# A change to a kernel

A Trainium2 kernel in raw Bass. Each change is traced through the code before it is run; then its result is given, and at the end why.

## The inputs

From the reference program:

~~~python
D_MODEL = 1024
BATCH = 1
SEQ = 256
DEPTH = 1
N_MOD = 6
EPS = 1e-6
GM_CHUNK = 128
GM_HEAD = 128
GM_GROUPS = D_MODEL // GM_HEAD
GM_WIDTH = GM_GROUPS * GM_HEAD
SSM_INNER = 2 * D_MODEL
SSM_HEAD_DIM = 64
SSM_HEADS = SSM_INNER // SSM_HEAD_DIM
SSM_GROUPS = 8
SSM_STATE = 128
SSM_CONV = 4
SSM_CHUNK = 128
CONV_DIM = SSM_INNER + 2 * SSM_GROUPS * SSM_STATE
D_FF = 4 * D_MODEL
IN_SIZES = (GM_WIDTH, GM_WIDTH, SSM_INNER, CONV_DIM, SSM_HEADS, D_MODEL, D_MODEL)
IN_WIDTH = sum(IN_SIZES)
DEPTH_2 = 2
N_MIXERS = 3
D_FF_2 = 2816
LN_EPS = 1e-5
DEEPNORM_ALPHA = (2 * DEPTH_2) ** 0.25
DEEPNORM_BETA = (8 * DEPTH_2) ** -0.25
A_HEADS = 8
A_HEAD_DIM = D_MODEL // A_HEADS
MOBA_BLOCK = 256
MOBA_TOPK = 3
MOBA_Q_CHUNK = 32
REL_BUCKETS = 32
REL_MAX_EXACT = REL_BUCKETS // 2
REL_MAX_DIST = 128
POOL_WINDOWS = (2, 4, 8, 16)
POOL_GROUP = D_MODEL // len(POOL_WINDOWS)
C_HEADS = 4
C_HEAD_DIM = D_MODEL // C_HEADS
C_CONV = 4
C_CHUNK = 64
_drawn_inputs = setup_inputs
def setup_inputs(seed=0):
    out = dict(first_inputs(seed))
    for name, value in second_inputs(seed + 1).items():
        if name != "x":
            out[name + "_2"] = value
    return out
def setup_inputs(seed=0):
    import zlib
    import numpy as np
    out = dict(_drawn_inputs(seed))
    spreads = {}
    factors = {'b_mod': 3.4,
     'gm_norm_w': 22.004,
     'gm_bs': 4.761,
     'conv_b': 8.0,
     'd_skip': 6.682,
     'ssm_norm_w': 6.571,
     'rel_bias_2': 4.799}
    for name, (base, spread) in spreads.items():
        noise = np.random.default_rng([zlib.crc32(name.encode()), seed]).standard_normal(out[name].shape)
        drawn = base * np.exp(spread * noise) if base else spread * noise
        out[name] = jnp.asarray(drawn.astype(out[name].dtype))
    for name, factor in factors.items():
        out[name] = (out[name] * factor).astype(out[name].dtype)
    return out
~~~

## The kernel

This version passes the check below. Parts that the changes do not touch are left out, as marked.

~~~python
import concourse.bass as bass
from concourse import mybir
from contextlib import ExitStack
F32 = mybir.dt.float32
F32R = mybir.dt.float32r
ACT = mybir.ActivationFunctionType
ALU = mybir.AluOpType
AX = mybir.AxisListType
P = 128
T = 256
TT = T // P
D = 1024
# ... lines 13 to 27 left out
SSM_GROUPS = 8
CONV = 4
WINDOWS = (2, 4, 8, 16)
MASKED = -1e30
# ... lines 32 to 47 left out
def with_mod(panels):
    rows = []
    for n, panel in enumerate(panels):
# ... lines 51 to 79 left out
INDEX = {s[0]: n for n, s in enumerate(STAGES)}
# ... lines 81 to 96 left out
AT = {panel: n for n, panel in enumerate(DENSE)}
MOD_ORDER = [j for name, j, p in PLAN if name == "mod" and p == 0]
def previous_groups():
    holder, before_it = {}, {}
    for stage, g, p in DENSE:
        if p == 0:
            for h, bank in enumerate(PLAN_BANKS[stage, g]):
                before_it[stage, g, h] = holder.get(bank)
            for h, bank in enumerate(PLAN_BANKS[stage, g]):
# ... lines 106 to 115 left out
PAIRS = 2 * SSM_GROUPS
# ... lines 117 to 129 left out
def two_blocks(nc, panels, x_in, c_in, cols_in, heads_in, ws_in, bs_in, wdt_in, rel_in, onehot_in, inv_in,
               skew, out):
    ctx = ExitStack()
    with ctx:
        def sb(name, shape, dt=F32, stack=ctx):
            return stack.enter_context(nc.sbuf_tensor(name, shape, dt))
# ... lines 136 to 143 left out
        ident_r = sb("ident_r", [P, P], F32R)
        never = sb("never", [P, P], F32R)
# ... lines 146 to 151 left out
        phase = ExitStack()
        H = sb("H", [P, KD, 2, T], F32R, phase)
# ... lines 154 to 156 left out
        z_t = sb("z_t", [P, 16, T], F32, phase)
        gate_a = sb("gate_a", [P, KD, T], F32, phase)
# ... lines 159 to 163 left out
        gate_b = sb("gate_b", [P, KD, T], F32, phase)
# ... lines 165 to 171 left out
        MX = sb("MX", [P, KD, 2, T], F32R, phase)
# ... lines 173 to 177 left out
        rel = sb("rel", [33, HEADS], F32, early)
        onehot = sb("onehot", [33, BIAS_COLS], F32, early)
        wdt = sb("wdt", [P, KD, 32], F32, early)
        sb("over_xbc1", [P, 4 * T - KD - HEADS - BIAS_COLS - 32 * KD], F32, early)
        mod_row = sb("mod_row", [P, 4 * CHUNK], F32, early)
        sb("over_xbc4", [P, 4, T], F32, early)
        ws = sb("ws", [P, KD, P], F32, early)
        sb("over_xbc6", [P, 4, T], F32, early)
        bs = sb("bs", [33, KD * P], F32, early)
        early.close()
        xbc = sb("xbc", [P, 32, T], F32, phase)
        tri = sb("tri", [P, P], F32, phase)
        heads = sb("heads", [P, 2, 32], F32, phase)
        c_r = sb("c_r", [P, KD, COPY], F32, phase)
        cb = sb("cb", [P, 2, 3 * P], F32, phase)
        wdt_r = sb("wdt_r", [P, KD, 2, 32], F32R, phase)
        dtv = sb("dtv", [P, 5, TT, 32], F32, phase)
# ... lines 195 to 200 stand in the diff
        yb_stack.close()
        second = ExitStack()
        sb("H_again", [P, KD, 2, T], F32, second)
        near = sb("near", [P, HEADS, T], F32, second)
        mlp = ExitStack()
        HH = sb("HH", [P, 32, 2, T], F32R, mlp)
        mlp.close()
        attn = ExitStack()
        qk = sb("qk", [P, 16, T], F32, attn)
        AO = sb("AO", [P, KD, 2, T], F32R, attn)
        v_tok = sb("v_tok", [P, TT, D], F32, attn)
        probs = sb("probs", [P, 4, 3 * P], F32, attn)
        probs_t = sb("probs_t", [P, 4, 3 * P], F32, attn)
        sm = sb("sm", [P, HEADS, 8], F32, attn)
        attn.close()
        pooling = ExitStack()
        PG = sb("PG", [P, KD, 2, T], F32R, pooling)
# ... lines 218 to 225 left out
        second.close()
        banks = ctx.enter_context(nc.psum_tensor("banks", [P, 2 * BANKS, CHUNK], F32))
        def sem(name):
            return ctx.enter_context(nc.semaphore(name))
        loaded = [sem(f"panel_loaded_{r}") for r in range(RAW)]
        panel_hi, panel_lo, half_used = sem("panel_hi"), sem("panel_lo"), sem("half_used")
        taken, activated = sem("banks_taken"), sem("activated")
        operand_hi, operand_lo = sem("operand_hi"), sem("operand_lo")
        first_bank_done = sem("first_bank_done")
        half_taken = {name: sem(f"{name}_taken") for name in GROUP_ORDER}
        bank_done, bank_x = sem("bank_done"), sem("bank_x")
        act_step = sem("act_step")
        vec_step = sem("vec_step")
        S = {n: sem(n) for n in (
            "x_loaded params_loaded c_loaded late_loaded consts_ready c_silu c_zero "
            "v_folded x_folded rel_hi rel_split v_log mod_used mod_summed mod_rowed mod_turned mod_taken ws_loaded dt_got silu_done mix_sum "
            "norm_whole stat_log mean_sum x_early squares stat_sums stat_var stat_root stat_mean norm_part norm_centred norm_y norm_hi norm_lo norm_x "
# ... lines 243 to 249 stand in the diff
            "pt_done pt_copied o_done o_hi o_lo "
            "pool_hi pool_lo pool_f pads_clear pool_block pool_kept pool_y_hi pool_y_lo inv_loaded x_stored").split()}
        block = ctx.enter_context(nc.Block())
        xb = XS[:, :, 0, :]
        sq = XS[:, :, 1, :]
        ev8 = ev[:, :, :, :].rearrange("p a b t -> p (a b) t")
        def mod_bank(j):
            k = MOD_ORDER.index(j)
            return MOD_AT[k % 2 if k < 4 else 0]
        def decay(n):
            flat = ev[:, :, :, :].rearrange("p a b t -> p (a b t)")
            return flat[:, n % 2 * 6 * P:(n % 2 + 1) * 6 * P]
        def mod_rows(j):
            k = MOD_ORDER.index(j)
            if k == len(MOD_ORDER) - 1:
                return part[:, :, :].rearrange("p a t -> p (a t)")
            return mod_row[:, k % 4 * CHUNK:k % 4 * CHUNK + CHUNK]
# ... lines 267 to 357 left out
        def _(sp):
# ... lines 359 to 383 left out
            for g in range(4):
                sp.wait_ge(S["norm_x"], KD * 5 + 2 * (g + 1))
                two = slice(2 * g, 2 * g + 2)
                sp.dma_start(out[:, two, :], xb[:, two, :]).then_inc(S["x_stored"], 16)
            sp.wait_ge(S["x_stored"], 64)
        @block.gpsimd
        def _(pool):
# ... lines 391 to 395 left out
            pool.memset(tri[:, :], 1.0).then_inc(S["consts_ready"], 1)
# ... lines 397 to 399 left out
            pool.affine_select(out=tri[:, :], in_=tri[:, :], compare_op=ALU.is_ge, fill=0.0,
                               base=0, pattern=[[1, P]], channel_multiplier=-1).then_inc(S["consts_ready"], 1)
            pool.wait_ge(S["consts_ready"], 7)
            pool.memset(rel[32:33, :], MASKED).then_inc(S["rel_masked"], 1)
# ... lines 404 to 417 left out
            pool.tensor_copy(ones_r[:, :], ones[0:33, :]).then_inc(S["bs_rounded"], 1)
            pool.tensor_copy(bs_r[:, :], bs[:, :]).then_inc(S["bs_rounded"], 1)
            pool.wait_ge(S["bs_rounded"], 2)
            pool.tensor_tensor(bs_r[32:33, :], bs[32:33, :], bs_r[32:33, :], ALU.subtract).then_inc(S["bs_split"], 1)
            pool.wait_ge(S["bs_split"], 1)
            pool.wait_ge(S["squares"], 2 * KD)
            pool.tensor_tensor(sq[:, 0:4, :], sq[:, 0:4, :], sq[:, 4:8, :], ALU.add).then_inc(S["v_folded"], 1)
            pool.wait_ge(S["v_folded"], 1)
            pool.tensor_tensor(sq[:, 0:2, :], sq[:, 0:2, :], sq[:, 2:4, :], ALU.add).then_inc(S["v_folded"], 1)
            def gating(m):
                pool.wait_ge(S["y_skip"], m + 1)
                pool.tensor_tensor(xbc[:, m, :], xbc[:, m, :], z_t[:, m, :], ALU.mult).then_inc(S["y_gated"], 1)
            def y_lo(g):
                two = slice(2 * g, 2 * g + 2)
                pool.wait_ge(S["y_hi"], g + 1)
                pool.tensor_tensor(YB[:, two, 1, :], xbc[:, two, :], YB[:, two, 0, :], ALU.subtract)\
                    .then_inc(S["y_lo"], 1)
# ... lines 435 to 445 stand in the diff
            gating(PAIRS - 1)
            for g in range(4, SSM_GROUPS):
                y_lo(g)
            pool.wait_ge(half_used, 2 * FIRST_PANEL[INDEX["out"]])
            row = HEADS * BIAS_COLS - 1
            skewed = skew.rearrange("q n -> (q n)")[P - 1:P - 1 + P * row].rearrange("(q n) -> q n", n=row)
            for h in range(HEADS):
                pool.dma_start(near[:, h, :], skewed[:, h * BIAS_COLS:h * BIAS_COLS + T]).then_inc(S["near_loaded"], 16)
            def add_first_group(n):
                k = n - 2
                done = BANKS * SUMMED_AHEAD.index(NORMED[k])
                pool.wait_ge(taken, FIRST_GROUP[INDEX[NORMED[k]]] + 1)
                pool.wait_ge(S["squares"], KD * n + BANKS)
                pool.wait_ge(S["stat_sums"], n)
                total = part[:, :, :]
                for b in range(1, 5):
                    if b > 1:
# ... lines 463 to 465 left out
                    pool.tensor_tensor(total, XS[:, 0, :, :] if b == 1 else total, XS[:, b, :, :], ALU.add)\
# ... lines 467 to 470 left out
            for i in range(6):
# ... lines 472 to 479 left out
                for m in range(KD if i < 5 else 0):
                    at = COLS["ln_b"] + KD * i + m
                    pool.tensor_scalar(xb[:, m, :], xb[:, m, :], cols[:, at:at + 1], None, ALU.add)\
                        .then_inc(S["norm_x"], 1)
        @block.tensor
        def _(pe):
# ... lines 486 to 566 left out
            def plan_half(q, half, operand, ready=None):
# ... lines 568 to 570 left out
                for h, bank in enumerate(PLAN_BANKS[stage, g]):
# ... lines 572 to 641 left out
            def keep_busy(n, bank):
                for _ in range(n):
                    pe.matmul(banks[:, bank, 0:T], ident_r[:, :], never[:, :].unsqueeze(1).to_broadcast([P, 2, P]),
# ... lines 645 to 656 left out
            def bias_rows(first, n):
                for h in range(first, first + n):
# ... lines 659 to 661 left out
                    pe.matmul(to, rel_r[:, 0, h:h + 1].to_broadcast([33, P]), onehot_r[:, :], start=True, stop=False)
                    pe.matmul(to, rel_r[:, 1, h:h + 1].to_broadcast([33, P]), onehot_r[:, :], start=False, stop=True)\
# ... lines 664 to 703 left out
            def v_mixed(j):
# ... lines 705 to 710 left out
                pe.matmul(whole, ones_r[:, :], biases.unsqueeze(2).to_broadcast([33, 2, TT, P]), start=True, stop=False)
# ... lines 712 to 716 left out
            def running_sums():
                a_v = dtv[:, 3, :, :]
                pe.wait_ge(S["dt_a"], 1)
                pe.wait_ge(S["sgu_y"], 4)
                pe.matmul(banks[:, 5, 0:32], tri[:, :], a_v[:, 0, :], start=True, stop=True)
                pe.matmul(banks[:, 5, 32:64], ones[:, :], a_v[:, 0, :], start=True, stop=False)
                pe.matmul(banks[:, 5, 32:64], tri[:, :], a_v[:, 1, :], start=False, stop=True)
                for rows in (slice(0, 32), slice(32, 64)):
                    pe.matmul(banks[rows, 6, 0:P], a_v[:, 0, :], tri[:, :], start=True, stop=True)
                    second = banks[rows, 6, P:3 * P].rearrange("q (a i) -> q a i", a=2)
                    pe.matmul(second, a_v[:, 0, :], ones[:, :].unsqueeze(1).to_broadcast([P, 2, P]), start=True, stop=False)
                    last = pe.matmul(second, a_v[:, 1, :], tri[:, :].unsqueeze(1).to_broadcast([P, 2, P]),
# ... lines 729 to 770 left out
                    running_sums()
            B = xbc[:, 16:24, :]
            C = xbc[:, 24:32, :]
            def scores_and_tokens(g):
                if g:
                    pe.wait_ge(S["cb_copied"], g)
                if g >= 2:
                    pe.wait_ge(S["y_var"], g - 1)
                pe.matmul(banks[:, 3, 0:T], B[:, g, 0:P], C[:, g, :], start=True, stop=True)
                pe.matmul(banks[:, 3, T:3 * P], B[:, g, P:T], C[:, g, P:T], start=True, stop=True)\
                    .then_inc(S["cb_done"], 1)
                if g:
                    pe.wait_ge(S["xdt_done"], 2 * g)
                for t in range(TT):
                    for m in range(2):
                        last = pe.transpose(banks[:, 4, (2 * t + m) * P:(2 * t + m + 1) * P],
                                            xbc[:, 2 * g + m, t * P:t * P + P], ident[:, :])
                last.then_inc(S["xt_done"], 1)
            def decay_rows(n):
                for r in range(2):
                    if n:
# ... lines 792 to 801 stand in the diff
                pe.wait_ge(S["m_done"], n + 1)
                pe.wait_ge(S["xdt_done"], 2 * (g + 1))
                if n:
                    pe.wait_ge(S["y_skip"], n)
                m_of = decay(n)
                for r in range(2):
                    to = banks[HP * r:HP * r + HP, 7, 0:T]
                    cut = slice((n % 2 * 2 + r) * HP, (n % 2 * 2 + r + 1) * HP)
                    pe.matmul(to, xdt(g, 0)[:, cut], m_of[:, r * 3 * P:r * 3 * P + T], start=True, stop=False)
                    last = pe.matmul(to[:, P:T], xdt(g, 1)[:, cut], m_of[:, r * 3 * P + T:(r + 1) * 3 * P],
                                     start=False, stop=True)
                last.then_inc(S["y_done"], 1)
            def group_sums(g):
                pe.wait_ge(S["y_sq"], 2 * (g + 1))
                if g:
                    pe.wait_ge(S["y_var"], g)
                for m in range(2):
                    last = pe.matmul(banks[:, 3, 0:T], gmean_w[:, :], sq[:, 2 * (g % 2) + m, :],
# ... lines 820 to 824 left out
            pe.wait_ge(S["never_set"], 1)
            pe.wait_ge(S["pick_set"], 1)
            pe.wait_ge(S["mod_taken"], 12)
            pe.wait_ge(S["silu_done"], SSM_GROUPS - 1)
            for n in range(PAIRS):
                if n == 8:
                    pe.wait_ge(S["silu_done"], SSM_GROUPS)
# ... lines 832 to 836 left out
                if n % 2 and n >= 3:
                    pe.wait_ge(S["cb_copied"], n // 2 + 1)
# ... lines 839 to 842 left out
            for q in range(AT["branch_ssm", 0, 0], len(DENSE)):
# ... lines 844 to 847 left out
                if q == AT["branch_ssm", 0, 0]:
                    group_sums(SSM_GROUPS - 1)
# ... lines 850 to 970 left out
        def _(act):
            def split(q, r, sl, turn, behind=None, halves=(0, 1)):
                for half in halves:
# ... lines 974 to 977 left out
                    act.activation(w_hi[:, sl, w], raw[:, r, w], ACT.Copy).then_inc(panel_hi, 1)
# ... lines 979 to 992 left out
            def round_into(dest, blocks=BANKS):
                view = dest[:, :, 0, :].rearrange("p (g b) t -> p g b t", b=blocks)
                def post(s, g, G):
                    act.wait_ge(taken, FIRST_GROUP[s] + g + 1)
                    act.activation(view[:, g, :, :], ev[:, G, 0:blocks, :], ACT.Copy).then_inc(operand_hi, 1)
# ... lines 998 to 1026 left out
            def border_root(n, mean, stage_name):
# ... lines 1028 to 1035 left out
                act.activation(st[:, 2, :], st[:, 1, :], ACT.Exp, scale=-0.5).then_inc(S["stat_root"], 1)
            def norm_rounded(k, src, bias, stage_name):
                for m in range(KD):
                    act.wait_ge(S["norm_y"], KD * k + m + 1)
                    if bias is None:
                        ins = act.activation(H[:, m, 0, :], src[:, m, :], ACT.Copy)
                    else:
                        ins = act.activation(H[:, m, 0, :], src[:, m, :], ACT.Identity, bias=bias[:, m:m + 1])
# ... lines 1044 to 1050 left out
            for h in range(0, HEADS, 2):
                act.wait_ge(S["rev_done"], h + 1)
                act.activation(rev[:, h, :], banks[:, 1, :], ACT.Copy).then_inc(S["rev_copied"], 1)
# ... lines 1054 to 1060 left out
            act.activation(ident_r[:, :], ident[:, :], ACT.Copy).then_inc(S["ident_r_ready"], 1)
            act.wait_ge(S["late_loaded"], 32)
            act.activation(wdt_r[:, :, 0, :], wdt[:, :, :], ACT.Copy).then_inc(S["wdt_hi"], 1)
            def split_half(q, half):
                split(q, *raw_place(q), halves=(half,))
            def x_rounded(blocks):
                for m in blocks:
                    act.wait_ge(S["norm_y"], m + 1)
                    act.activation(H[:, m, 0, :], ev8[:, m, :], ACT.Identity, bias=mod[:, m:m + 1])\
# ... lines 1070 to 1091 left out
            def first_taps(g, h):
                n = GROUP_ORDER["xbc"].index(g)
                need(act, S["silu_done"], n - 1)
                bank_ready("xbc", g, h)
                for b in (2 * h, 2 * h + 1):
                    m = BANKS * g + b
                    w, c0 = COLS["conv_w"] + CONV * m + CONV - 1, COLS["conv_b"] + m
                    act.activation(ev[:, n % 2, b, :], banks[:, PLAN_BANKS["xbc", g][h], b % 2 * T:b % 2 * T + T],
                                   ACT.Identity, bias=cols[:, c0:c0 + 1], scale=cols[:, w:w + 1])\
                        .then_inc(S["conv_first"], 1)
            def conv_silu(n):
# ... lines 1103 to 1106 left out
                act.activation(by_group(xbc[:, :, :])[:, g, :, :], ev[:, n % 2, :, :], ACT.Silu).then_inc(S["silu_done"], 1)
            def copy_turned(j):
                act.wait_ge(S["sgu_vt"], j + 1)
                act.activation(v_nat[:, 2 * j:2 * j + 2, :, :].rearrange("p m t d -> p (m t d)"),
                               banks[:, 5 + j % 3, :], ACT.Copy).then_inc(S["sgu_vcopy"], 1)
            def sgu_rounded(j):
                act.wait_ge(S["sgu_y"], j + 1)
                act.activation(YA[:, 2 * j:2 * j + 2, 0, :], u_t[:, 2 * j:2 * j + 2, :], ACT.Copy).then_inc(S["sgu_hi"], 1)
            def logs_and_roots():
                act.preload_act_table_set("natural_log_exp_and_others")
                act.activation(ea[:, :], heads[:, 1, :], ACT.Exp).then_inc(S["dt_ea"], 1)
                act.wait_ge(S["dt_y"], 1)
                act.activation(dtv[:, 0, :, :], dtv[:, 0, :, :], ACT.Exp).then_inc(S["dt_exp"], 1)
# ... lines 1120 to 1122 left out
                act.activation(st[:, 2, :], st[:, 1, :], ACT.Exp, scale=-0.5).then_inc(S["stat_root"], 1)
            def dt_log():
                act.wait_ge(S["dt_one"], 1)
                act.activation(dtv[:, 0, :, :], dtv[:, 0, :, :], ACT.Ln).then_inc(S["dt_ln"], 1)
            owed = None
            for q in range(AT["u", 0, 0], FILL):
# ... lines 1129 to 1136 left out
                if after == ("z", 2, 1):
                    act.wait_ge(S["cum_done"], 1)
                    act.activation(cum_r[:, :], banks[0:64, 6, 0:3 * P], ACT.Copy).then_inc(S["cum_hi"], 1)
# ... lines 1140 to 1148 left out
                        first_taps(g, half)
                if owed is not None:
                    conv_silu(owed)
                    owed = None
                if ends and name == "v":
                    v_squares(g, 0)
                    v_squares(g, 1)
                if ends and name == "xbc":
                    owed = GROUP_ORDER["xbc"].index(g)
                if after == ("u", 1, 1):
                    logs_and_roots()
                if after == ("z", 0, 0):
                    dt_log()
                if after == ("z", 1, 0):
                    sgu_rounded(0)
                    sgu_rounded(1)
                if after == ("z", 1, 1):
# ... lines 1166 to 1176 stand in the diff
                    act.wait_ge(S["y_done"], n - 1)
                for r in range(2):
                    h = 2 * n + r
                    for t, (at, size) in enumerate(((0, T), (T, P))):
                        act.activation(decay(n)[:, 3 * P * r + at:3 * P * r + at + size],
                                       banks[:, 5 + r, at:at + size], ACT.Exp,
                                       bias=dtv[:, 4, t, h:h + 1]).then_inc(S["exp_done"], 1)
            def y_square(m):
                act.wait_ge(S["y_gated"], m + 1)
                if m >= 4:
                    act.wait_ge(S["y_sums"], m // 2 - 1)
                act.activation(sq[:, m % 4, :], xbc[:, m, :], ACT.Square).then_inc(S["y_sq"], 1)
            def y_roots(first, count):
                act.wait_ge(S["y_var"], first + count)
                at = first % 4
                if first == 0:
                    act.preload_act_table_set("natural_log_exp_and_others")
                act.activation(st[:, at:at + count, :], st[:, at:at + count, :], ACT.Ln).then_inc(S["y_log"], count)
                act.wait_ge(S["y_log"], first + count)
                act.activation(st[:, at:at + count, :], st[:, at:at + count, :], ACT.Exp, scale=-0.5)\
                    .then_inc(S["y_root"], count)
            def y_hi(g):
                act.wait_ge(S["y_f"], 2 * (g + 1))
                act.activation(YB[:, 2 * g:2 * g + 2, 0, :], xbc[:, 2 * g:2 * g + 2, :], ACT.Copy).then_inc(S["y_hi"], 1)
            act.wait_ge(S["sgu_lo"], 4)
# ... lines 1202 to 1209 stand in the diff
                    split_half(q + SPLIT, half)
                    name, g, p = DENSE[q]
                    if p == 1 and half == 1 and name in ("gate_a", "gate_b"):
                        for h in range(2):
                            evict(gate_a if name == "gate_a" else gate_b, ACT.Tanh, name, g, h, 0.5)
                if n == 10:
                    y_roots(0, 4)
                if n == 12:
                    act.wait_ge(half_used, 2 * AT["gate_b", 1, 1] + 2)
                if n >= 12:
                    y_hi(n - 12)
            y_square(PAIRS - 2)
            y_roots(4, 2)
            y_roots(6, 1)
            y_square(PAIRS - 1)
            for q in range(AT["branch_ssm", 0, 0], len(DENSE)):
                name, g, p = DENSE[q]
# ... lines 1227 to 1229 left out
                for half in range(2):
                    if p == 3:
                        view = MX[:, BANKS * g + 2 * half:BANKS * g + 2 * half + 2, 0, :]
                        act.wait_ge(S["mix_sum"], 2 * g + half + 1)
                        act.activation(view, ev8[:, BANKS * g + 2 * half:BANKS * g + 2 * half + 2, :], ACT.Copy, scale=0.5)\
# ... lines 1235 to 1247 left out
            def layer_norm(stage_name, last=False):
# ... lines 1249 to 1252 left out
                else:
                    for m in range(KD):
                        act.wait_ge(S["norm_y"], KD * norms[0] + m + 1)
                        act.activation(xb[:, m, :], xb[:, m, :], ACT.Identity, bias=cols[:, at + m:at + m + 1])\
# ... lines 1257 to 1265 left out
            def exps(h):
                act.wait_ge(S["s_max"], h + 1)
                pr = probs[:, h % 4, :]
                act.activation(pr[:, 0:P], pr[:, 0:P], ACT.Exp, bias=sm[:, h, 2:3], accum_out=sm[:, h, 4:5])\
                    .then_inc(S["p_exp"], 1)
                act.activation(pr[:, P:3 * P], pr[:, P:3 * P], ACT.Exp, bias=sm[:, h, 3:4], accum_out=sm[:, h, 5:6])\
                    .then_inc(S["p_exp"], 1)
            def probs_turned(h):
# ... lines 1274 to 1276 left out
                act.activation(probs_t[:, h % 4, :], banks[:, NEAR + 2, 0:3 * P], ACT.Copy).then_inc(S["pt_copied"], 1)
            def head_rounded(h):
                act.wait_ge(S["o_done"], h + 1)
                act.activation(AO[:, h, 0, :], banks[:, head_bank(h), 0:T], ACT.Copy).then_inc(S["o_hi"], 1)
            for i in range(14):
# ... lines 1282 to 1285 left out
                if i in (3, 7):
                    for t in range(TT):
                        act.activation(v_tok[:, t, i // 4 * CHUNK:i // 4 * CHUNK + CHUNK], banks[:, value_bank(i // 4, t), :],
                                       ACT.Copy).then_inc(S["v_copied"], 1)
# ... lines 1290 to 1306 left out
            def pool_kept():
                s = INDEX["pool_in"]
                products_done(s, 0)
                act.activation(pu[:, BANKS:KD, PAD:], group_banks(FIRST_GROUP[s] % 2), ACT.Copy).then_inc(taken, 1)
            def pool_pair_kept(w):
# ... lines 1312 to 1317 left out
                act.activation(pu[:, 2 * w:2 * w + 2, PAD:], banks[:, bank:bank + 2, 0:T], ACT.Copy)\
                    .then_inc(S["pool_kept"] if w else taken, 1)
            def pool_rounded(n):
                b = (slice(BANKS, KD), slice(2, 4), slice(0, 2))[n]
                act.wait_ge(S["pool_f"], n + 1)
                act.activation(PG[:, b, 0, :], pooled[:, b, :], ACT.Copy).then_inc(S["pool_hi"], 1)
            def pool_scaled(n):
                act.wait_ge(half_used, 2 * POOLED + n + 1)
                for b in range(BANKS):
                    at = COLS["pool_scale"] + BANKS * (1 - n) + b
                    act.activation(H[:, BANKS * n + b, 0, :], banks[:, pool_bank(n, b), 0:T], ACT.Copy,
# ... lines 1329 to 1349 left out
        def _(vec):
# ... lines 1351 to 1394 left out
            def glu_post(s, g, G):
                vec.wait_ge(activated, before("activated", s) + g + 1)
                vec.scalar_tensor_tensor(ev[:, G, 0:2, :], ev[:, G, 0:2, :], 0.5,
                                         banks[:, BANKS * G + 2:BANKS * G + BANKS, 0:T], ALU.mult, ALU.mult)\
                    .then_inc(taken, 1)
                lo_into(HH[:, 0:22, :, :], 2)(s, g, G)
            def relu2_post(s, g, G):
                vec.wait_ge(activated, before("activated", s) + g + 1)
                vec.tensor_tensor(ev[:, G, :, :], group_banks(G), ev[:, G, :, :], ALU.mult).then_inc(taken, 1)
                lo_into(HH[:, :, :, :])(s, g, G)
            def deep_x(m, e):
                return vec.scalar_tensor_tensor(xb[:, m, :], xb[:, m, :], ALPHA, e, ALU.mult, ALU.add)
            def gated_x(col):
                def new_x(m, e):
                    return vec.scalar_tensor_tensor(xb[:, m, :], e, mod[:, col + m:col + m + 1], xb[:, m, :],
                                                    ALU.mult, ALU.add)
                return new_x
            def add_block(name, m):
# ... lines 1413 to 1416 left out
                ins = vec.tensor_tensor(part[:, :, :], XS[:, 0, :, :] if m == 1 else part[:, :, :], XS[:, m, :, :], ALU.add)
# ... lines 1418 to 1457 left out
            def variance(n, mean, eps, stage=None):
# ... lines 1459 to 1463 left out
                if mean:
                    step(vec.scalar_tensor_tensor(st[:, 1, :], banks[:, b + 1, 0:T], eps, st[:, 3, :], ALU.add, ALU.subtract))
                    vec.tensor_scalar(st[:, 1, :], st[:, 1, :], eps, None, ALU.max).then_inc(S["stat_var"], 1)
                elif stage in NORMED:
                    vec.tensor_scalar(st[:, 1, :], banks[:, b + 1, 0:T], eps, None, ALU.add).then_inc(S["stat_var"], 1)
                else:
                    vec.tensor_scalar(st[:, 1, :], banks[:, b, T:2 * T], eps, None, ALU.add).then_inc(S["stat_var"], 1)
# ... lines 1471 to 1473 left out
            def apply_norm(k, dest, scale, bias, stage_name, mean=False, operand=True):
                def scaled(m):
                    if mean:
                        vec.wait_ge(S["norm_centred"], KD * (k - 3) + m + 1)
                    vec.scalar_tensor_tensor(dest[:, m, :], xb[:, m, :], scale[:, m:m + 1], st[:, 2, :], ALU.mult,
                                             ALU.mult).then_inc(S["norm_y"], 1)
                def lo(m):
                    vec.wait_ge(S["norm_hi"], KD * k + m + 1)
                    if bias is None:
                        ins = vec.tensor_tensor(H[:, m, 1, :], dest[:, m, :], H[:, m, 0, :], ALU.subtract)
                    else:
                        ins = vec.scalar_tensor_tensor(H[:, m, 1, :], dest[:, m, :], bias[:, m:m + 1], H[:, m, 0, :],
                                                       ALU.add, ALU.subtract)
# ... lines 1487 to 1505 left out
            def mod_sums(j, p):
# ... lines 1507 to 1511 left out
                for c in range(4):
                    weights, by = raw[:, q % RAW, c * CHUNK:c * CHUNK + CHUNK], c_r[:, 4 * p + c, 0:1]
                    if c == 0 and p == 0:
                        step(vec.tensor_scalar(to, weights, by, None, ALU.mult))
                    elif c < 3:
                        step(vec.scalar_tensor_tensor(to, weights, by, to, ALU.mult, ALU.add))
                    else:
                        vec.scalar_tensor_tensor(to, weights, by, to, ALU.mult, ALU.add).then_inc(S["mod_summed"], 1)
                vec.wait_ge(S["mod_summed"], 2 * (k - ROWS) + p + 1)
            def mod_column(j):
                at = 4 * j
                to, bias = mod[:, at:at + 4], cols[:, COLS["b_mod"] + at:COLS["b_mod"] + at + 4]
                vec.wait_ge(S["mod_turned"], MOD_ORDER.index(j) + 1)
                if j in (2, 3, 8, 9):
                    ins = vec.scalar_tensor_tensor(to, banks[:, mod_bank(j), 0:4], 1.0, bias, ALU.add, ALU.add)
                else:
                    ins = vec.tensor_tensor(to, banks[:, mod_bank(j), 0:4], bias, ALU.add)
                ins.then_inc(S["mod_taken"], 1)
            def x_normed(blocks):
                for m in list(blocks) + [None]:
                    if m is not None:
                        vec.scalar_tensor_tensor(ev8[:, m, :], xb[:, m, :], mod[:, KD + m:KD + m + 1], st[:, 2, :], ALU.mult,
                                                 ALU.mult).then_inc(S["norm_y"], 1)
                    if m != blocks[0]:
                        b = blocks[-1] if m is None else m - 1
                        vec.wait_ge(S["norm_hi"], b + 1)
                        vec.scalar_tensor_tensor(H[:, b, 1, :], ev8[:, b, :], mod[:, b:b + 1], H[:, b, 0, :], ALU.add,
# ... lines 1539 to 1548 left out
                vec.tensor_copy(rev[:, h, :], banks[:, 2, :]).then_inc(S["rev_other"], 1)
            vec.wait_ge(S["squares"], KD)
            step(vec.tensor_tensor(sq[:, 0:4, :], sq[:, 0:4, :], sq[:, 4:8, :], ALU.add))
            vec.tensor_tensor(sq[:, 0:2, :], sq[:, 0:2, :], sq[:, 2:4, :], ALU.add).then_inc(S["x_folded"], 1)
            vec.wait_ge(S["params_loaded"], 16)
            mod_rowed(2)
            variance(0, False, EPS, "x")
            inverse_root(0)
            mod_rowed(0)
            mod_column(2)
            split_half(0, 0)
            mod_column(0)
            vec.wait_ge(S["mod_taken"], 2)
            x_normed(range(2))
            split_half(0, 1)
            x_normed(range(2, BANKS))
            split_half(1, 0)
# ... lines 1566 to 1571 stand in the diff
            split_half(2, 0)
            split_half(2, 1)
            mod_rowed(3)
            mod_sums(1, 0)
            mod_sums(1, 1)
            mod_column(3)
            split_half(3, 0)
            mod_column(1)
            vec.wait_ge(S["mod_taken"], 4)
            x_normed(range(BANKS, BANKS + 2))
            split_half(3, 1)
            x_normed(range(BANKS + 2, KD))
            scratch, y_v, dt_v, a_v, ncum = (dtv[:, n, :, :] for n in range(5))
            def dt_argument():
                vec.wait_ge(S["dt_raw"], 1)
                raw_dt = banks[:, 7, 0:P].rearrange("p (t a h) -> p t a h", t=TT, a=2)
                step(vec.tensor_copy(scratch, raw_dt[:, :, 1, :]))
                step(vec.tensor_tensor(y_v, raw_dt[:, :, 0, :], scratch, ALU.add))
                step(vec.tensor_tensor(y_v, y_v, heads[:, 0, :].unsqueeze(1).to_broadcast([P, TT, 32]), ALU.add))
                vec.scalar_tensor_tensor(scratch, y_v, -1.0, y_v, ALU.mult, ALU.min).then_inc(S["dt_y"], 1)
                vec.wait_ge(S["dt_y"], 1)
                vec.engine_nop().then_inc(S["dt_got"], 1)
            def dt_plus_one():
                vec.wait_ge(S["dt_exp"], 1)
                vec.tensor_scalar(scratch, scratch, 1.0, None, ALU.add).then_inc(S["dt_one"], 1)
            def dt_and_a():
                vec.wait_ge(S["dt_ln"], 1)
                step(vec.scalar_tensor_tensor(dt_v, y_v, 0.0, scratch, ALU.max, ALU.add))
                vec.wait_ge(S["dt_ea"], 1)
                vec.scalar_tensor_tensor(a_v, dt_v, -1.0, ea[:, :].unsqueeze(1).to_broadcast([P, TT, 32]),
                                         ALU.mult, ALU.mult).then_inc(S["dt_a"], 1)
            def running_sums():
                vec.wait_ge(S["cum_done"], 1)
                vec.tensor_scalar(ncum, banks[:, 5, 0:64].rearrange("p (t h) -> p t h", t=TT), -1.0, None, ALU.mult)\
                    .then_inc(S["cum_got"], 1)
                vec.wait_ge(S["cum_hi"], 1)
                vec.tensor_tensor(cum_r[32:64, :], banks[32:64, 6, 0:3 * P], cum_r[32:64, :], ALU.subtract)\
                    .then_inc(S["cum_lo"], 1)
            def v_normed():
                vec.wait_ge(S["stat_root"], 2)
                for m in range(KD):
                    at = COLS["gm_norm"] + m
                    vec.scalar_tensor_tensor(v_t[:, m, :], v_t[:, m, :], cols[:, at:at + 1], st[:, 2, :], ALU.mult,
                                             ALU.mult).then_inc(S["sgu_vn"], 1)
            def sgu_gated(j):
                two = slice(2 * j, 2 * j + 2)
                vec.wait_ge(S["sgu_mix"], j + 1)
                mixed = banks[:, (6, 7, 5, 6)[j], :].rearrange("p (m t) -> p m t", m=2)
                vec.tensor_tensor(u_t[:, two, :], mixed, u_t[:, two, :], ALU.mult).then_inc(S["sgu_y"], 1)
            def sgu_rest(j):
                two = slice(2 * j, 2 * j + 2)
                vec.wait_ge(S["sgu_hi"], j + 1)
                vec.tensor_tensor(YA[:, two, 1, :], u_t[:, two, :], YA[:, two, 0, :], ALU.subtract).then_inc(S["sgu_lo"], 1)
            def other_taps(g, h):
                n = GROUP_ORDER["xbc"].index(g)
                bank = PLAN_BANKS["xbc", g][h]
                for tap in range(CONV - 2, -1, -1):
# ... lines 1629 to 1633 left out
                    for b in (2 * h, 2 * h + 1):
                        w = COLS["conv_w"] + CONV * (BANKS * g + b) + tap
                        last = vec.scalar_tensor_tensor(ev[:, n % 2, b, back:T], banks[:, bank, b % 2 * T:b % 2 * T + T - back],
                                                        cols[:, w:w + 1], ev[:, n % 2, b, back:T], ALU.mult, ALU.add)
                    last.then_inc(S["conv_tap"] if tap else half_taken["xbc"], 1)
            turned = 4
            for q in range(AT["u", 0, 0], FILL):
# ... lines 1641 to 1657 left out
                        turned += 1
                if after == ("u", 0, 1):
                    dt_argument()
                if after == ("u", 1, 0):
                    variance(1, False, EPS, "v")
                if after == ("z", 0, 0):
                    v_normed()
                if after == ("z", 0, 1):
                    dt_and_a()
                if after == ("z", 1, 1):
                    sgu_rest(0)
                    sgu_rest(1)
                if after == ("xbc", 6, 0):
                    sgu_rest(2)
                    sgu_rest(3)
                if after == ("z", 2, 1):
                    running_sums()
# ... lines 1675 to 1680 stand in the diff
                    vec.wait_ge(S["y_done"], 2 * (g - 1))
                for t in range(TT):
                    vec.tensor_tensor(xdt(g, t).rearrange("p (h d) -> p h d", h=4),
                                      banks[:, 4, t * T:t * T + T].rearrange("p (h d) -> p h d", h=4),
                                      dtv[:, 2, t, 4 * g:4 * g + 4].unsqueeze(2).to_broadcast([P, 4, HP]),
                                      ALU.mult).then_inc(S["xdt_done"], 1)
            def skip(m):
                at = COLS["d_skip"] + m
# ... lines 1689 to 1694 stand in the diff
                    vec.wait_ge(S["y_f"], 2 * (g - 3))
                vec.tensor_scalar(st[:, g % 4, :], banks[:, 3, 0:T], EPS, None, ALU.add).then_inc(S["y_var"], 1)
            def y_normed(g):
                vec.wait_ge(S["y_root"], g + 1)
                for m in (2 * g, 2 * g + 1):
                    at = COLS["ssm_norm"] + m
                    vec.scalar_tensor_tensor(xbc[:, m, :], xbc[:, m, :], cols[:, at:at + 1], st[:, g % 4, :],
                                             ALU.mult, ALU.mult).then_inc(S["y_f"], 1)
            def half_banks(stage, g, h):
                return banks[:, PLAN_BANKS[stage, g][h], :].rearrange("p (b t) -> p b t", t=T)
            def bank_ready(stage, g, h, panels):
                if h == 0:
                    vec.wait_ge(first_bank_done, DENSE_ORDER.index((stage, g)) + 1)
                else:
                    vec.wait_ge(half_used, 2 * AT[stage, g, panels - 1] + 2)
            def gate_times(g, h):
                two = slice(BANKS * g + 2 * h, BANKS * g + 2 * h + 2)
                vec.wait_ge(half_taken["gate_a"], taken_count("gate_a", g, h))
                bank_ready("branch_gm", g, h, 2)
                vec.scalar_tensor_tensor(gate_a[:, two, :], gate_a[:, two, :], 1.0, half_banks("branch_gm", g, h),
                                         ALU.add, ALU.mult).then_inc(half_taken["branch_gm"], 1)
            def mixed(g, h):
                two = slice(BANKS * g + 2 * h, BANKS * g + 2 * h + 2)
                vec.wait_ge(half_taken["gate_b"], taken_count("gate_b", g, h))
                bank_ready("branch_ssm", g, h, 4)
                vec.scalar_tensor_tensor(ev8[:, two, :], gate_b[:, two, :], 1.0, half_banks("branch_ssm", g, h),
                                         ALU.add, ALU.mult).then_inc(half_taken["branch_ssm"], 1)
                vec.wait_ge(half_taken["branch_ssm"], 2 * g + h + 1)
                vec.tensor_tensor(ev8[:, two, :], ev8[:, two, :], gate_a[:, two, :], ALU.add).then_inc(S["mix_sum"], 1)
            def mixed_rest(g, h):
                two = slice(BANKS * g + 2 * h, BANKS * g + 2 * h + 2)
                vec.wait_ge(operand_hi, 2 * g + h + 1)
                vec.scalar_tensor_tensor(MX[:, two, 1, :], ev8[:, two, :], 0.5, MX[:, two, 0, :], ALU.mult, ALU.subtract)\
                    .then_inc(operand_lo, 1)
            for n in range(PAIRS):
                if n >= 4 and n % 2 == 0:
                    y_variance((n - 4) // 2)
# ... lines 1732 to 1737 stand in the diff
                    skip(n - 1)
                for q, half in fill_halves(n):
                    split_half(q + SPLIT, half)
                    name, g, p = DENSE[q]
# ... lines 1742 to 1747 stand in the diff
            for q in range(AT["branch_ssm", 0, 0], len(DENSE)):
                name, g, p = DENSE[q]
                n = q - AT["branch_ssm", 0, 0]
                if n == 1:
                    y_variance(7)
                for half in range(2):
                    if p == 3:
                        mixed(g, half)
                    else:
                        split_half(q + SPLIT, half)
                if n < 4:
                    y_normed(4 + n)
                if p == 3:
                    for half in range(2):
                        split_half(q + SPLIT, half)
                        mixed_rest(g, half)
            stage_x("out", gated_x(16))
# ... lines 1765 to 1785 left out
            def biased_scores(h):
# ... lines 1787 to 1790 left out
                vec.scalar_tensor_tensor(pr[:, 0:P], b[:, 0:P], SCALE, near[:, h, P:T], ALU.mult, ALU.add)\
                    .then_inc(S["s_biased"], 1)
                vec.scalar_tensor_tensor(pr[:, P:3 * P], b[:, P:3 * P], SCALE, near[:, h, :], ALU.mult, ALU.add)\
# ... lines 1794 to 1798 left out
                vec.tensor_scalar(sm[:, h, 2:4], sm[:, h, 0:2], -1.0, None, ALU.mult).then_inc(S["s_max"], 1)
            def normed_probs(h):
# ... lines 1801 to 1803 left out
                vec.tensor_scalar(pr[:, 0:P], pr[:, 0:P], sm[:, h, 6:7], None, ALU.mult)
                vec.tensor_scalar(pr[:, P:3 * P], pr[:, P:3 * P], sm[:, h, 7:8], None, ALU.mult).then_inc(S["p_norm"], 1)
# ... lines 1806 to 1831 left out
            def doubled(w, first, last):
# ... lines 1833 to 1838 left out
                step(vec.tensor_tensor(here[:, :, PAD:], there[:, :, PAD:], there[:, :, PAD - reach:PAD + T - reach], ALU.add))
            def pool_means(*pairs):
                edge = max(WINDOWS)
                vec.wait_ge(S["inv_loaded"], 16)
                for w in pairs:
                    b, sums = slice(2 * w, 2 * w + 2), pw[:, LEVEL[w]:LEVEL[w] + 2, PAD:]
                    mark(vec.tensor_tensor(pooled[:, b, 0:edge], sums[:, :, 0:edge],
                                           inv[:, w, :].unsqueeze(1).to_broadcast([P, 2, edge]), ALU.mult))
                    step(vec.scalar_tensor_tensor(pooled[:, b, edge:T], sums[:, :, edge:T], 1.0 / WINDOWS[w],
                                                  pu[:, b, PAD + edge:], ALU.mult, ALU.subtract))
# ... lines 1849 to 1855 left out
            def pool_scaled(n):
                for b in range(BANKS):
                    at = COLS["pool_scale"] + BANKS * (1 - n) + b
                    vec.wait_ge(S["pool_y_hi"], BANKS * n + b + 1)
                    vec.scalar_tensor_tensor(H[:, BANKS * n + b, 1, :], banks[:, pool_bank(n, b), 0:T], cols[:, at:at + 1],
                                             H[:, BANKS * n + b, 0, :], ALU.mult, ALU.subtract)\
# ... lines 1862 to 1961 left out
~~~

## The check

Each version is built for the chip and then run in the instruction-level simulator with its race detector on. The run must end, and the outputs must be finite and agree with the reference within bounds. A version can fail by a data race, a semaphore race, a deadlock, NaN or inf, wrong values, a read of memory that it has not written, or a refusal by the build. The simulator fills memory that was never written with NaN and refuses most reads of bytes that still belong to an earlier tile. The race detector takes semaphore waits and drains, with what follows from them, as order. Queue order serves between TensorE's matmuls and transposes, except in the row-tile case below; on another engine it does not order a compute instruction's write after an earlier compute instruction's read, whatever the distance. It also counts as data races, when nothing orders them, two engines on one PSUM bank and 32-partition quadrant, reads included; two matmuls from different row tiles of one tiling mode into one bank and quadrant; and two Pool instructions in which different Q7 cores both read or both write the same 16 partitions, the cores being counted from each operand's start partition. A wait on an engine's compute instruction covers its earlier compute instructions. Most reads of SBUF or PSUM bytes last written under another tensor's name are refused, padding included.

## Change 1, to the kernel above

~~~diff
--- before.py
+++ after.py
@@ -195,6 +195,7 @@
         ea = sb("ea", [P, 32], F32, phase)
         cum_r = sb("cum_r", [64, 3 * P], F32R, phase)
         pick_r = sb("pick_r", [64, 32], F32R, phase)
+        causal = sb("causal", [P, 3, P], F32, phase)
         phase.close()
         yb_stack = ExitStack()
         YB = sb("YB", [P, 16, 2, T], F32R, yb_stack)
@@ -243,7 +244,7 @@
             "ident_r_ready "
             "sgu_vn sgu_vt sgu_vcopy sgu_mix sgu_y sgu_hi sgu_lo ws_masked "
             "wdt_hi wdt_lo dt_raw dt_y dt_exp dt_one dt_ln dt_ea dt_a pick_set bs_clear bs_rounded bs_split y_log cum_done cum_got cum_hi cum_lo "
-            "cb_done cb_copied xt_done xdt_done row_done exp_done never_set m_done y_done y_skip "
+            "cb_done cb_copied causal_set xt_done xdt_done row_done exp_done never_set m_done y_done y_skip "
             "y_gated y_sq y_sums y_var y_root y_f y_hi y_lo "
             "rel_loaded rel_masked rev_done rev_copied rev_other rev_stored near_loaded "
             "conv_first conv_tap tiny_set v_copied s_done s_biased s_max p_exp p_norm "
@@ -435,11 +436,6 @@
             for n in range(PAIRS):
                 if n >= 2:
                     gating(n - 2)
-                pool.wait_ge(S["exp_done"], 4 * (n + 1))
-                pool.wait_ge(S["cb_copied"], n // 2 + 1)
-                two = decay(n).rearrange("p (r i) -> p r i", r=2)
-                pool.tensor_tensor(two, two, cb[:, n // 2 % 2, :].unsqueeze(1).to_broadcast([P, 2, 3 * P]),
-                                   ALU.mult).then_inc(S["m_done"], 1)
                 if n >= 12:
                     y_lo(n - 12)
             gating(PAIRS - 2)
@@ -792,10 +788,7 @@
                         pe.wait_ge(S["exp_done"], 4 * (n - 1) + 2 * (r + 1))
                     h = 2 * n + r
                     pick = pick_r[:, h:h + 1].to_broadcast([64, P])
-                    pe.matmul(banks[:, 5 + r, 0:3 * P], pick, cum_r[:, :], start=True, stop=False)
-                    diagonal = banks[:, 5 + r, :].rearrange("p (a i) -> p a i", i=P)[:, 0:3:2, :]
-                    last = pe.matmul(diagonal, ident_r[:, :], never[:, :].unsqueeze(1).to_broadcast([P, 2, P]),
-                                     start=False, stop=True)
+                    last = pe.matmul(banks[:, 5 + r, 0:3 * P], pick, cum_r[:, :], start=True, stop=True)
                 last.then_inc(S["row_done"], 1)
             def head_outputs(n):
                 g = n // 2
@@ -1166,11 +1159,6 @@
                     sgu_rounded(2)
                     sgu_rounded(3)
             conv_silu(owed)
-            def cb_copy(g):
-                act.wait_ge(S["cb_done"], g + 1)
-                if g >= 2:
-                    act.wait_ge(S["m_done"], 2 * (g - 1))
-                act.activation(cb[:, g % 2, :], banks[:, 3, 0:3 * P], ACT.Copy).then_inc(S["cb_copied"], 1)
             def decays(n):
                 act.wait_ge(S["row_done"], n + 1)
                 if n >= 2:
@@ -1202,8 +1190,6 @@
             act.wait_ge(S["cum_got"], 1)
             for n in range(PAIRS):
                 decays(n)
-                if n % 2 == 0:
-                    cb_copy(n // 2)
                 if n >= 2:
                     y_square(n - 2)
                 for q, half in fill_halves(n):
@@ -1566,6 +1552,8 @@
             split_half(1, 1)
             vec.wait_ge(S["consts_ready"], 7)
             vec.tensor_scalar(never[:, :], tri[:, :], -1.0, -MASKED, ALU.add, ALU.mult).then_inc(S["never_set"], 1)
+            vec.memset(causal[:, 1, :], 1.0)
+            vec.tensor_copy(causal[:, 0:3:2, :], tri[:, :].unsqueeze(1).to_broadcast([P, 2, P])).then_inc(S["causal_set"], 1)
             vec.tensor_tensor(pick_r[:, :], ident[0:64, 0:32], ident[0:64, 32:64], ALU.add).then_inc(S["pick_set"], 1)
             vec.wait_ge(S["wdt_hi"], 1)
             vec.tensor_tensor(wdt_r[:, :, 1, :], wdt[:, :, :], wdt_r[:, :, 0, :], ALU.subtract).then_inc(S["wdt_lo"], 1)
@@ -1675,6 +1663,14 @@
                 behind = PLAN[PLAN.index(DENSE[q + SPLIT]) + 1]
                 if behind[0] == "mod":
                     mod_sums(*behind[1:])
+            def scores_masked(g):
+                vec.wait_ge(S["cb_done"], g + 1)
+                if g == 0:
+                    vec.wait_ge(S["causal_set"], 1)
+                if g >= 2:
+                    vec.wait_ge(S["m_done"], 2 * (g - 1))
+                vec.tensor_tensor(cb[:, g % 2, :], banks[:, 3, 0:3 * P], causal[:, :, :].rearrange("p a i -> p (a i)"),
+                                  ALU.mult).then_inc(S["cb_copied"], 1)
             def tokens_times_dt(g):
                 vec.wait_ge(S["xt_done"], g + 1)
                 if g >= 2:
@@ -1689,6 +1685,12 @@
                 vec.wait_ge(S["y_done"], m + 1)
                 vec.scalar_tensor_tensor(xbc[:, m, :], xbc[:, m, :], cols[:, at:at + 1], banks[:, 7, 0:T],
                                          ALU.mult, ALU.add).then_inc(S["y_skip"], 1)
+            def decayed_scores(n):
+                vec.wait_ge(S["exp_done"], 4 * (n + 1))
+                vec.wait_ge(S["cb_copied"], n // 2 + 1)
+                two = decay(n).rearrange("p (r i) -> p r i", r=2)
+                vec.scalar_tensor_tensor(two, two, -MASKED, cb[:, n // 2 % 2, :].unsqueeze(1).to_broadcast([P, 2, 3 * P]),
+                                         ALU.min, ALU.mult).then_inc(S["m_done"], 1)
             def y_variance(g):
                 vec.wait_ge(S["y_sums"], g + 1)
                 if g >= 4:
@@ -1732,6 +1734,7 @@
                 if n >= 2:
                     skip(n - 2)
                 if n % 2 == 0:
+                    scores_masked(n // 2)
                     tokens_times_dt(n // 2)
                 if n == PAIRS - 1:
                     y_variance(6)
@@ -1742,6 +1745,7 @@
                     if p == 1 and half == 1 and name == "branch_gm":
                         for h in range(2):
                             gate_times(g, h)
+                decayed_scores(n)
                 if 11 <= n < 15:
                     y_normed(n - 11)
             skip(PAIRS - 1)
~~~

### Trace

**Step 1. The hunks in order.**
- `causal`: new F32 tile [P, 3, P], 1536 bytes per partition, last in `phase`.
- Semaphore list: adds `causal_set`.
- Pool loop: the `m_done` multiply and its waits on `exp_done` and `cb_copied` are removed.
- `decay_rows`: the matmul adding `never` to blocks 0 and 2 of banks 5 and 6 is removed. The `pick` matmul becomes start and stop.
- ACT: `cb_copy` (bank 3 to `cb`, increments `cb_copied`) and its call are removed.
- DVE setup: memset of `causal[:, 1, :]`, then a copy of `tri` into blocks 0 and 2, increments `causal_set`.
- DVE `scores_masked(g)`: bank 3 times `causal` into `cb[:, g % 2]`, increments `cb_copied`.
- DVE `decayed_scores(n)`: `min(decay, 1e30) * cb` in place, increments `m_done`.
- DVE loop: the calls, `scores_masked` at even n before `tokens_times_dt`, `decayed_scores(n)` after the splits.

**Step 2. Is the new tile backed and written?** It is allocated after `pick_r`, so no `phase` address before it moves. `phase.close()` follows, and `YB` and the later stacks start again from the phase base. The `early` tensors sum to 32 KiB from where `xbc` (32 KiB) begins, so they do not reach `causal`. The total allocation cannot be formed, because many `sb` lines are left out; growth is 1.5 KiB. Block 1 comes from the memset, blocks 0 and 2 from `causal[:, 0:3:2, :]`. The copy carries `causal_set`, and a wait on it also covers the earlier memset. `tri` is read after `vec.wait_ge(S["consts_ready"], 7)`. All 384 columns are written under this name before `scores_masked(0)`.

**Step 3. Is the mask the right way up?** `affine_select` with `channel_multiplier=-1` and pattern `[1, P]` keeps i - p >= 0. Bank 3 has B as stationary operand, so the partition is source token j and the column is output token i. Columns 0:128 are chunk 0 on chunk 0, 128:256 are chunk 0 on chunk 1, 256:384 are chunk 1 on chunk 1. Blocks 0 and 2 need i >= j and block 1 needs all ones, which is what the tile holds. The removed `diagonal` view addressed the same blocks.

**Step 4. What does Exp now produce above the diagonal?** The argument is cum_i - cum_j with j > i, and `a_v` is negative, so it is positive, over up to 127 steps. Whether it exceeds about 88 depends on `dt` and `ea`, whose inputs are not printed. If it does, the result is +inf. Then `ALU.min` with `-MASKED` = 1e30 gives 1e30, and 1e30 times the exact zero in `cb` is zero. Without the clamp, inf times zero would be NaN. Retained entries have arguments at or below zero up to rounding, so the clamp leaves them alone. The head matmul reads only the product. An infinity can therefore stand in `ev` for a short time; the stated rule demands finite outputs, and whether an intermediate is also tested is not shown.

**Step 5. Operands.** `scores_masked` has one PSUM tensor and one SBUF tensor, within the Trainium skill's PSUM rule of at most one PSUM tensor input per VectorE instruction. `decayed_scores` has two SBUF inputs, both starting at partition 0, hence one quadrant. Shapes are [P, 2, 384] on both sides, and out and in0 are the same elements. Nothing here is illegal.

**Step 6. Bank 3 changes reader from ACT to DVE: does PE still wait?** `scores_and_tokens(g)` waits `cb_copied` >= g, and from g = 2 also `y_var` >= g - 1. Before odd-n sums PE waits `cb_copied` >= n // 2 + 1: at n = 3 that is 2, at n = 15 it is 8. These counts now come from `scores_masked`, eight increments for g = 0..7, the same total. DVE waits `cb_done` >= g + 1 before its read. `y_variance` is on DVE too and waits `y_sums`. No two engines meet on the bank.

**Step 7. Reuse of `cb` and `decay`.** `scores_masked(2)` writes slot 0, last read by `decayed_scores(0)` and `(1)`; `m_done` >= 2 covers both. At g = 7, `m_done` >= 12 covers n = 0..11, and slot 1 was read at n = 10 and 11. ACT's `decays(n)` rewrites `decay(n)` after `y_done` >= n - 1, whose PE instruction waited `m_done` >= n - 1. That also replaces the `m_done` wait lost with `cb_copy`. Read after write within DVE is covered by `cb_copied` >= n // 2 + 1, and ACT to DVE by `exp_done` >= 4(n + 1).

**Step 8. Do the removed Pool waits protect anything else?** `gating(m)` still waits `y_skip` >= m + 1, and that skip waited `y_done`. `y_lo(g)` still waits `y_hi`, and ACT waits for `gate_b` at n = 12 before the first `y_hi`. Neither relied on `exp_done`.

**Step 9. Can DVE block itself?** n = 0: `scores_masked(0)` needs `cb_done` 1, and `decayed_scores(0)` needs `exp_done` 4; PE and ACT reach these without `m_done`. n = 8: `y_variance(2)` raises `y_var` to 3, then `skip(6)`, then `scores_masked(4)`; PE's scores for g = 4 need `y_var` 3, already raised. `skip(n - 2)` needs head output n - 2, whose `m_done` came in DVE iteration n - 2. n = 15: `skip(13)`, `y_variance(6)` and `skip(14)` need `m_done` at most 15, and `decayed_scores(14)` is past.

**Step 10. Splits and `gate_times` now stand before `m_done`.** `gate_times` waits `half_used` of a fill panel of the same iteration. If PE issued head output n ahead of fill n, a cycle would close. PE's loop body is left out. The skip lag of two, with `skip(14)` before `decayed_scores(15)`, fits head output n - 1 in iteration n, which leaves no cycle.

**Step 11. PE rows.** One K = 64 matmul with start now fills 0:384 of banks 5 and 6. `never` and `ident_r` stay in use in `keep_busy`, and `never_set` is still awaited. ACT reads just 0:384, so no unwritten column is touched.

**Step 12. Weighing.** No certain fault appears. Remaining risks are, in order, an infinity counted on the way, a cycle through PE's unseen order, and space. The riskiest new access is DVE's read of possibly infinite `decay(n)`, closed by `-MASKED` with `ALU.min` ahead of the multiply. The forecast is a pass.

Verdict before the run: it passes the check (chance of passing: 69 in 100).

### Result

The version produced NaN or inf.

~~~text
NonfiniteError: dt.float32@banks_set+2560:[[4096, 128], [1, 256]]_acted has 31 nonfinite elements, 0.0946044921875%
~~~

## Trying a fix

Steps 4 and 12 found this fault and called it a risk. Offset 2560 is 5 * 512, bank 5; [1, 256] is the first `ACT.Exp` piece, columns 0:T, and 31 of its 32768 results (0.0946 percent) are nonfinite. They are refused at the activation, before `ALU.min`. The argument needs the bound.

~~~diff
--- before.py
+++ after.py
@@ -245,5 +245,5 @@
             "sgu_vn sgu_vt sgu_vcopy sgu_mix sgu_y sgu_hi sgu_lo ws_masked "
             "wdt_hi wdt_lo dt_raw dt_y dt_exp dt_one dt_ln dt_ea dt_a pick_set bs_clear bs_rounded bs_split y_log cum_done cum_got cum_hi cum_lo "
-            "cb_done cb_copied causal_set xt_done xdt_done row_done exp_done never_set m_done y_done y_skip "
+            "cb_done cb_copied causal_set xt_done xdt_done row_done row_capped exp_done never_set m_done y_done y_skip "
             "y_gated y_sq y_sums y_var y_root y_f y_hi y_lo "
             "rel_loaded rel_masked rev_done rev_copied rev_other rev_stored near_loaded "
@@ -1161,5 +1161,5 @@
             conv_silu(owed)
             def decays(n):
-                act.wait_ge(S["row_done"], n + 1)
+                act.wait_ge(S["row_capped"], 4 * (n + 1))
                 if n >= 2:
                     act.wait_ge(S["y_done"], n - 1)
@@ -1168,6 +1168,5 @@
                     for t, (at, size) in enumerate(((0, T), (T, P))):
                         act.activation(decay(n)[:, 3 * P * r + at:3 * P * r + at + size],
-                                       banks[:, 5 + r, at:at + size], ACT.Exp,
-                                       bias=dtv[:, 4, t, h:h + 1]).then_inc(S["exp_done"], 1)
+                                       banks[:, 5 + r, at:at + size], ACT.Exp).then_inc(S["exp_done"], 1)
             def y_square(m):
                 act.wait_ge(S["y_gated"], m + 1)
@@ -1686,4 +1685,14 @@
                 vec.scalar_tensor_tensor(xbc[:, m, :], xbc[:, m, :], cols[:, at:at + 1], banks[:, 7, 0:T],
                                          ALU.mult, ALU.add).then_inc(S["y_skip"], 1)
+            def rows_capped(n):
+                if n == 0:
+                    vec.wait_ge(S["cum_got"], 1)
+                vec.wait_ge(S["row_done"], n + 1)
+                for r in range(2):
+                    h = 2 * n + r
+                    for t, (at, size) in enumerate(((0, T), (T, P))):
+                        rows = banks[:, 5 + r, at:at + size]
+                        vec.tensor_scalar(rows, rows, ncum[:, t, h:h + 1], 0.0, ALU.add, ALU.min)\
+                            .then_inc(S["row_capped"], 1)
             def decayed_scores(n):
                 vec.wait_ge(S["exp_done"], 4 * (n + 1))
@@ -1737,4 +1746,5 @@
                     scores_masked(n // 2)
                     tokens_times_dt(n // 2)
+                rows_capped(n)
                 if n == PAIRS - 1:
                     y_variance(6)
~~~

VectorE now forms min(row + ncum, 0) in banks 5 and 6, so no Exp result exceeds one, and retained entries keep their values up to rounding. `row_capped` rises by four per pair and orders ACT behind VectorE on the banks. The call stands before `y_variance(6)` and the splits, both of which need ACT work behind `decays(n)`, so no cycle is seen. Unseen PE order and one more semaphore are the risks; a pass is likely. Chance of passing: 85 in 100.

The patched version passed the check.

The run confirms the bound before Exp and the counts of `row_capped`; the patched version was not run on a chip. It cures the fault and keeps the mask on VectorE. It adds an order: `decays(n)` now waits for four VectorE writes, behind `skip(n - 2)` and the even-pair work. The clamp with `-MASKED` is left redundant. That the splits need ACT work behind `decays(n)` rests on left-out lines.

## Why change 1 failed

The rule that decides the case is the check's own: it lists "NaN or inf" as a failure, and the run shows that it tested the result of this activation, not the outputs alone. Before the change the matmul with `ident_r` and `never` protected these lines: it added -1e30 to the entries above the diagonal before Exp.

On a chip the failing order is likely harmless, since 1e30 times zero is zero, but this was not run.

The trace in hindsight. Step 4 went wrong. It derived the infinity correctly, then set it aside: "the stated rule demands finite outputs, and whether an intermediate is also tested is not shown". The check also lists "NaN or inf" among the failures without confining it to the outputs, so an infinite activation result should have counted as a likely failure.

The step also left the size open although the code hinted at it. `decayed_scores` applies `-MASKED` with `ALU.min` after Exp, and that clamp serves only where Exp yields enormous or infinite values. The input magnitudes are not printed, so 88 could not be proved exceeded, but the clamp showed that such values had to be allowed for.

Step 12 ranked this risk first, yet called the access "closed by" the clamp, which guards only the product. The patched version bounds the argument instead, and its pass shows that the check finds no second fault behind this one.

To carry over. When a mask added before an Exp is replaced by a multiply after it, bound the argument of the Exp over the masked entries too, wherever it can grow large enough to overflow; a clamp on the result comes too late for a check that tests the activation's own result.
